# A change to a kernel

A Trainium2 kernel in Tile. Each change is traced through the code before it is run; then its result is given, and at the end why.

## The inputs

From the reference program:

~~~python
D_MODEL = 2048
BATCH = 1
SEQ = 256
DEPTH = 2
CTX_LEN = 256
GRID_W = 64
W_A = 1024
HEAD_DIM = 64
N_HEADS = W_A // HEAD_DIM
W_B = 1024
POOL_WINDOWS = (2, 4, 8, 16)
N_POOL_GROUPS = len(POOL_WINDOWS)
POOL_GROUP_W = W_B // N_POOL_GROUPS
R_DECAY = 64
R_ICLR = 64
R_VRES = 32
NORM_EPS = 1e-6
GN_EPS = HEAD_DIM * 1e-5
OFF_RKV = 0
OFF_POOL = OFF_RKV + 3 * W_A
OFF_GATE_A = OFF_POOL + W_B
OFF_GATE_B = OFF_GATE_A + W_A
OFF_DECAY = OFF_GATE_B + W_B
OFF_ICLR = OFF_DECAY + 2 * R_DECAY
OFF_MERGE = OFF_ICLR + 2 * R_ICLR
IN_WIDTH = OFF_MERGE + 2 * D_MODEL
kernel_name = 'hybrid_bi_rwkv7_multipool_prefix_dit'
_drawn_inputs = setup_inputs
def setup_inputs(seed: int = 0) -> dict:
    key = jax.random.key(seed)
    ks = jax.random.split(key, 32)
    f32 = jnp.float32
    def nrm(k, shape, scale):
        return jax.random.normal(k, shape, f32) * scale
    L = DEPTH
    return {
        'x': nrm(ks[0], (BATCH, SEQ, D_MODEL), 1.0),
        'c': nrm(ks[1], (BATCH, D_MODEL), 1.0),
        'ctx': nrm(ks[2], (BATCH, CTX_LEN, D_MODEL), 1.0),
        'c_ctx': nrm(ks[3], (D_MODEL,), 1.0),
        'ada_w': nrm(ks[4], (L, D_MODEL, 3 * D_MODEL), 0.5 * D_MODEL ** -0.5),
        'ada_b': nrm(ks[5], (L, 3 * D_MODEL), 0.02),
        'norm_g': 1.0 + nrm(ks[6], (L, D_MODEL), 0.02),
        'w_in': nrm(ks[7], (L, D_MODEL, IN_WIDTH), D_MODEL ** -0.5),
        'tok_mu': jax.random.uniform(ks[8], (L, 3, W_A), f32),
        'decay_w0': jax.random.uniform(ks[9], (L, 2, W_A), f32, -5.0, 0.0),
        'decay_lora_b': nrm(ks[10], (L, 2, R_DECAY, W_A), 0.1 * R_DECAY ** -0.5),
        'iclr_a0': nrm(ks[11], (L, 2, W_A), 0.1),
        'iclr_lora_b': nrm(ks[12], (L, 2, R_ICLR, W_A), 0.1 * R_ICLR ** -0.5),
        'key_k': 0.85 + nrm(ks[13], (L, W_A), 0.05),
        'key_a': 1.0 + nrm(ks[14], (L, 2, W_A), 0.05),
        'bonus_rk': nrm(ks[15], (L, 2, N_HEADS, HEAD_DIM), 0.1),
        'gn_w': 1.0 + nrm(ks[16], (L, W_A), 0.02),
        'gn_b': nrm(ks[17], (L, W_A), 0.02),
        'vres_v0': nrm(ks[18], (L - 1, W_A), 0.1),
        'vres_lora_a': nrm(ks[19], (L - 1, D_MODEL, R_VRES), D_MODEL ** -0.5),
        'vres_lora_b': nrm(ks[20], (L - 1, R_VRES, W_A), 0.1 * R_VRES ** -0.5),
        'pool_w': nrm(ks[21], (L, N_POOL_GROUPS, POOL_GROUP_W, POOL_GROUP_W), POOL_GROUP_W ** -0.5),
        'pool_scale': 1.0 + nrm(ks[22], (L, W_B), 0.05),
        'w_out_a': nrm(ks[23], (L, W_A, D_MODEL), W_A ** -0.5),
        'w_out_b': nrm(ks[24], (L, W_B, D_MODEL), W_B ** -0.5),
        'w_out': nrm(ks[25], (L, D_MODEL, D_MODEL), D_MODEL ** -0.5),
        'final_g': 1.0 + nrm(ks[26], (D_MODEL,), 0.02),
    }
def setup_inputs(seed=0):
    import zlib
    import numpy as np
    out = dict(_drawn_inputs(seed))
    spreads = {}
    factors = {'ada_b': 3.12,
     'norm_g': 7.306,
     'decay_lora_b': 64.0,
     'iclr_a0': 8.0,
     'iclr_lora_b': 7.015,
     'key_k': 162.94,
     'key_a': 5.403,
     'gn_w': 200.0,
     'gn_b': 200.0,
     'vres_v0': 8.0,
     'vres_lora_a': 8.0,
     'vres_lora_b': 8.0,
     'pool_scale': 42.892,
     'final_g': 24.3,
     'ctx': 4.738,
     'c_ctx': 8.0,
     'decay_w0': 2.918}
    for name, (base, spread) in spreads.items():
        noise = np.random.default_rng([zlib.crc32(name.encode()), seed]).standard_normal(out[name].shape)
        drawn = base * np.exp(spread * noise) if base else spread * noise
        out[name] = jnp.asarray(drawn.astype(out[name].dtype))
    for name, factor in factors.items():
        out[name] = (out[name] * factor).astype(out[name].dtype)
    return out
~~~

## The kernel

This version passes the check below. Parts that the changes do not touch are left out, as marked.

~~~python
from contextlib import ExitStack
import concourse.bass as bass
import concourse.tile as tile
from concourse import mybir
from concourse._compat import with_exitstack
F32 = mybir.dt.float32
R32 = mybir.dt.float32r
I32 = mybir.dt.int32
F16 = mybir.dt.float16
U8 = mybir.dt.uint8
AF = mybir.ActivationFunctionType
ALU = mybir.AluOpType
L = 2
D = 2048
KD = D // 128
T = 512
TC = 256
NP = 8
CDEC = 0.6065306597126334
NORM_EPS = 1e-6
GN_EPS = 64 * 1e-5
SW = 3
WAIT, NEAR = 500.0, 1
LN2 = 0.6931471805599453
SC = 1024.0
WR, WH, LA, SA = 3, 3, 6, 3
NS, SL = 2, 1000
NU = (0, 1)
ZD = (0, 0)
N1, LA0, G0, LAG = 2, 20, 2, 4
AH, PACE, MG = 400.0, 600.0, (1000.0, 600.0)
V_MU, V_W0, V_A0, V_KK, V_KA, V_RK = 0, 24, 40, 56, 64, 80
V_GNW, V_GNB, V_PS, V_V0, V_NG, V_AB = 96, 104, 112, 120, 128, 144
NV = 192
X_OMU, X_HW0, X_HKA, X_OKA, X_HGN = 0, 24, 56, 72, 88
NX = 120
C_ID, C_PC, C_CB, C_END = 0, 128, 192, 208
M_CM, M_BO, M_MM, M_END = 0, 128, 256, 768
# ... lines 39 to 57 left out
):
    nc = tc.nc
    PS = bass.MemoryType.PSUM
    const = ctx.enter_context(tc.tile_pool(name="const", bufs=1))
    xn_p = ctx.enter_context(tc.tile_pool(name="xn", bufs=1))
    wr_p = ctx.enter_context(tc.tile_pool(name="wr", bufs=WR))
    wh_p = ctx.enter_context(tc.tile_pool(name="wh", bufs=WH))
    wl_p = ctx.enter_context(tc.tile_pool(name="wl", bufs=WH))
    dr_p = ctx.enter_context(tc.tile_pool(name="dr", bufs=1, space=bass.MemoryType.DRAM))
    pmm = ctx.enter_context(tc.tile_pool(name="pmm", bufs=2, space=PS))
    piv = ctx.enter_context(tc.tile_pool(name="piv", bufs=3, space=PS))
    pch = ctx.enter_context(tc.tile_pool(name="pch", bufs=2, space=PS))
    py = ctx.enter_context(tc.tile_pool(name="py", bufs=1, space=PS))
    d_vf = [dr_p.tile([128, T], F32, name=f"d_vf{p}") for p in range(NP)]
    d_mg = [[dr_p.tile([128, T], F32, name=f"d_mg{i}_{f}") for f in range(KD)] for i in range(2)]
    d_m1 = [dr_p.tile([128, T], F32, name=f"d_m1_{f}") for f in range(KD)]
    d_ya = [dr_p.tile([128, T], F32, name=f"d_ya{p}") for p in range(NP)]
    d_ga = [dr_p.tile([128, T], F32, name=f"d_ga{p}") for p in range(NP)]
    d_yb = [dr_p.tile([128, T], F32, name=f"d_yb{p}") for p in range(NP)]
    d_h1 = [dr_p.tile([128, TC], F32, name=f"d_h1_{f}") for f in range(KD)]
    cs_t = const.tile([128, C_CB], F32, name="cs_t")
    pm_t = const.tile([128, 6, 2, 64], U8, name="pm_t")
    ve_t = const.tile([128, L, NV], F32, name="ve_t")
    fg_t = const.tile([128, KD], F32, name="fg_t")
    vx_t = const.tile([128, L, NX], F32, name="vx_t")
    id16 = const.tile([128, 64], F16, name="id16")
    smask = const.tile([128, 528], F16, name="smask")
    mm16 = const.tile([128, 512], F16, name="mm16")
    cm_r = const.tile([128, 128], R32, name="cm_r")
    bo_r = const.tile([128, 128], R32, name="bo_r")
    rq_t = const.tile([128, 1], F32, name="rq_t")
    svp = const.tile([128, KD, 6], F32, name="svp")
    comb = const.tile([128, 8], F32, name="comb")
    modv = const.tile([128, L, 3, KD, 2], F32, name="modv")
    n16 = const.tile([128, 8, 128], F16, name="n16")
    nlo = const.tile([128, 8, 64], F16, name="nlo")
    zb = const.tile([128, 8, 64], F16, name="zb")
    ident = cs_t[:, C_ID:C_ID + 128]
    ada_r = const.tile([128, 256], F32, name="ada_r")
    mmask = mm16.rearrange("p (h d t) -> p h d t", h=2, d=2)
    V = lambda l, c: ve_t[:, l, c:c + 1]
    VX = lambda l, c: vx_t[:, l, c:c + 1]
    E = dict(pe=0.0, act=0.0, dve=0.0, pool=0.0, sp=0.0)
    rt, rd, old = {}, {}, {}
    def nm(ap):
        return ap.tensor.name
    def rdy(*aps):
        return max(rt.get(nm(a), 0.0) for a in aps)
    def clk(eng, cost, o, ins, lag=60.0):
        t = max(E[eng], rd.get(old.get(nm(o)), 0.0))
        for a in ins:
            t = max(t, rt.get(nm(a), 0.0))
        t += cost
        E[eng] = t
        rt[nm(o)] = t + lag
        for a in ins:
            rd[nm(a)] = t + lag
    class Slots:
        def __init__(self, pool, bufs=1):
            self.pool, self.bufs, self.h = pool, bufs, {}
        def tile(self, shape, dt, tag, name, bufs=None):
            t = self.pool.tile(shape, dt, tag=tag, name=name, **({} if bufs is None else dict(bufs=bufs)))
            n = bufs or self.bufs
            h = self.h.setdefault(tag, [])
            h.append(nm(t))
            if len(h) > n:
                old[nm(t)] = h.pop(0)
            return t
        def free(self, tag, n):
            h = self.h.get(tag, [])
            k = n - 1 - (self.bufs - len(h))
            return rd.get(h[k], 0.0) if k >= 0 else 0.0
    xn_p, py = Slots(xn_p), Slots(py)
    wr_p, wh_p, wl_p = Slots(wr_p, WR), Slots(wh_p, WH), Slots(wl_p, WH)
    pmm, piv, pch = Slots(pmm, 2), Slots(piv, 3), Slots(pch, 2)
    def psum(ap):
        return nm(ap).startswith("ps_")
    def size(ap):
        n = 1
        for s in ap.shape[1:]:
            n *= s
        return n
    def mm(out, lhsT, rhs, start=True, stop=True, dep=True):
        nc.tensor.matmul(out=out, lhsT=lhsT, rhs=rhs, start=start, stop=stop)
        n, m = size(rhs), size(lhsT)
        dt = lhsT.dtype
        if dt == F32:
            c = 110 if m <= 32 else 360 if n < 32 else 1.6 * n if n > 64 else 190 if m > 64 else 78
        elif dt == R32:
            c = max(0.4225 * n, 109) + 75 * (kind[0] != dt)
        else:
            c = 28 if m > 64 else 18
        kind[0] = dt
        clk("pe", c, out, (lhsT, rhs) if dep else (), 200.0)
    kind = [R32]
    def act(out, in_, func=AF.Copy, scale=1.0, bias=None):
        kw = {} if bias is None else dict(bias=bias)
        nc.scalar.activation(out=out, in_=in_, func=func, scale=scale, **kw)
        c = (50 if psum(in_) else 90) + 0.84 * size(out) + 93 * ((not isinstance(scale, float)) + (bias is not None))
        clk("act", c, out, (in_,), 140.0)
    NE = ("pool", "pool")
    ENG = {"dve": nc.vector, "pool": nc.gpsimd}
    def tt(out, a, b, op, eng="dve"):
        ENG[eng].tensor_tensor(out=out, in0=a, in1=b, op=op)
        clk(eng, 65 + (1.05 if eng == "dve" else 2.0) * size(out), out, (a, b), 140.0)
    def stt(out, a, s, b, op0, op1):
        nc.vector.scalar_tensor_tensor(out=out, in0=a, scalar=s, in1=b, op0=op0, op1=op1)
        clk("dve", 65 + 1.05 * size(out), out, (a, b), 140.0)
    def ts(out, a, s1, op0, s2=None, op1=None, eng="dve"):
        kw = {} if op1 is None else dict(op1=op1)
        ENG[eng].tensor_scalar(out=out, in0=a, scalar1=s1, scalar2=s2, op0=op0, **kw)
        n = size(out)
        c = 75 + 1.8 * n if eng == "pool" else 120 + 0.95 * n if psum(a) else 60 + 0.52 * n if n > 300 else 75 + 0.65 * n
        clk(eng, c, out, (a,), 140.0)
    def cp(out, a, eng="dve"):
        ENG[eng].tensor_copy(out=out, in_=a)
        clk(eng, 50 + (0.7 if eng == "dve" else 3.8) * size(out), out, (a,), 140.0)
    def soft(t):
        return max(t, E["dve"] - PACE, E["act"] - PACE)
    def rsqrt(x, y, c):
        act(y, x.bitcast(I32), AF.Exp, -0.5 * LN2 / 2.0 ** 23, rq_t)
        for _ in range(2):
            yield rdy(y) - AH
            act(c, y, AF.Square)
            yield rdy(c) - AH
            stt(c, c, -0.5, x, ALU.mult, ALU.mult)
            stt(y, c, 1.5, y, ALU.add, ALU.mult)
    late, pend, fins = [], [], []
    def flush_fins(n):
        while len(fins) > n:
            late.remove(fins[0])
            fins[0][1]()
    def later(t, fn):
        x = (t, fn)
        late.append(x)
        return x
    def do_late(force=False):
        i = 0
        while i < len(late):
            if force or late[i][0] <= E["pe"]:
                late.pop(i)[1]()
            else:
                i += 1
    def flush(tag=None, dram=None):
        for e in list(pend):
            if (tag is None and dram is None) or (tag and e[0] == tag) or (dram and e[1] == dram):
                late.remove(e[2])
                e[2][1]()
    def store(out, in_, tag):
        def fn():
            nc.scalar.dma_start(out=out, in_=in_)
            E["act"] = max(E["act"], rt.get(nm(in_), 0.0)) + 60
            rd[nm(in_)] = E["act"] + 2200
            pend.remove(e)
        e = [tag, nm(out), None]
        pend.append(e)
        e[2] = later(rdy(in_) + 200, fn)
    def load(out, in_, eng=None):
        flush(dram=nm(in_))
        (eng or nc.sync).dma_start(out=out, in_=in_)
        rt[nm(out)] = max(E["pe"], E["sp"], rd.get(old.get(nm(out)), 0.0)) + 3500
    class Pool:
        def __init__(self, name):
            self.cm = tc.tile_pool(name=name, bufs=1, reuse_waits="tile")
            self.p = Slots(self.cm.__enter__())
        def tile(self, shape, dt, tag, name, bufs=1):
            flush(tag)
            return self.p.tile(shape, dt, tag=tag, name=name, bufs=bufs)
        def close(self):
            flush()
            self.cm.__exit__(None, None, None)
    def split(raw, hi, lo, eng="dve"):
        act(hi, raw)
        tt(lo, raw, hi, ALU.subtract, eng)
    xh, xl, hn = [None] * KD, [None] * KD, [None] * KD
    def xtile(x, k, dt, name):
        return xn_p.tile([128, T], dt, tag=f"x{x}{k}", name=name)
    def setup():
        tmp = lambda shape, k, name: xn_p.tile(shape, F32, tag=f"xh{k}", name=name)
# ... lines 237 to 276 left out
    class Unit:
        def __init__(self, chunks, steps, pre=None, post=None, need=None, raw=False, ready=None, hold=None):
            self.chunks, self.steps, self.pre, self.post, self.need = chunks, steps, pre, post, need
            for c in chunks:
                c.setdefault("raw", raw)
                if "grp" not in c:
                    c.update(grp=dict(src=c["src"]), sl=None)
            self.ready, self.hold, self.tail = ready, hold, False
    def zipped(a, b):
        na, nb = len(a.chunks), len(b.chunks)
        order = sorted([((i + 0.5) / na, 0, i) for i in range(na)] + [((i + 0.5) / nb, 1, i) for i in range(nb)])
        pos = {(w, i): j for j, (_, w, i) in enumerate(order)}
        steps = [(pos[w, i], f) for w, u in ((0, a), (1, b)) for i, f in u.steps]
        def pre():
            for u in (a, b):
                if u.pre:
                    u.pre()
        def post():
            for u in (a, b):
                if u.post:
                    u.post()
        return Unit([(a, b)[w].chunks[i] for _, w, i in order], steps, pre, post, a.need, False, a.ready, a.hold)
    class Main:
        def __init__(self):
            self.q1, self.q2 = [], []
            self.seq = []
            self.li = self.si = self.ti = self.mi = 0
            self.la = LA
            self.wide = None
        def slots(self, sh):
            return (wh_p.tile(sh, R32, tag="wh", name="whi"), wl_p.tile(sh, R32, tag="wl", name="wlo"))
        def more(self, p, hs, ls):
            n = [0]
            def get(sh):
                i = n[0] % (WH + len(hs))
                n[0] += 1
                if i < WH:
                    return self.slots(sh)
                (th, bh), (tl, bl) = hs[i - WH], ls[i - WH]
                return (p.tile(sh, R32, tag=th, name="whi", bufs=bh), p.tile(sh, R32, tag=tl, name="wlo", bufs=bl))
            self.wide, self.sw = get, WH + len(hs)
        def empty(self):
            return not (self.q1 or self.q2) and self.mi >= len(self.seq)
# ... lines 320 to 333 left out
        def ahead(self):
            while self.li < self.mi + self.la + (self.sw if self.wide else 0):
# ... lines 336 to 339 left out
                if "t" not in g:
# ... lines 341 to 343 left out
                    else:
# ... lines 345 to 348 left out
                        r = wr_p.tile(list(src.shape), F32, tag="wr", name="wr")
# ... lines 350 to 371 left out
        def time(self):
            self.ahead()
            if self.mi >= len(self.seq):
                return None
            c = self.seq[self.mi]
            u = c["u"]
            if c["first"] and c["pos"] == 0 and u.ready and not u.ready():
                return None
            if c["last"] and c["pos"] == len(c["steps"]) and u.need and not u.need():
                return None
            return rdy(c["r"]) if c["raw"] else rdy(c["h"], c["l"])
        def step(self):
# ... lines 384 to 391 left out
            if c["pos"] == len(c["steps"]):
# ... lines 393 to 396 left out
                for k in ("r", "h", "l"):
                    c.pop(k, None)
                self.mi += 1
    M = Main()
    def pieces(src, load, ck, **kw):
        out = []
        for i in range(0, src.shape[1], load):
            g = dict(src=src[:, i:i + load], **kw)
            out += [dict(src=src[:, j:j + ck], grp=g, sl=slice(j - i, j - i + ck)) for j in range(i, i + load, ck)]
        return out
    def proj(src, nk, rhs, ts_, post, ck=4, **kw):
        st = {}
        n = ts_.stop - ts_.start
        def pre():
            st["ps"] = pmm.tile([128, T], F32, tag="mm", name="ps_mm")
        def mk(k):
            def step(c):
                ps = st["ps"][:, 0:n]
                rh, rl = rhs(k)
                q = k % ck
                mm(ps, c["h"][:, q, :], rh[:, ts_], start=(k == 0), stop=False)
                mm(ps, c["h"][:, q, :], rl[:, ts_], start=False, stop=False)
                mm(ps, c["l"][:, q, :], rh[:, ts_], start=False, stop=(k == nk - 1))
            return (k // ck, step)
        return Unit(pieces(src, 2 * ck, ck), [mk(k) for k in range(nk)], pre, lambda: post(st["ps"][:, 0:n]), **kw)
    gens = []
    pace = lambda: max(E["dve"], E["act"]) - PACE
    def due(x):
        return max(x[0], piv.free("iv", x[1])) if isinstance(x, tuple) else x
    def run():
        while True:
            do_late()
            best, bt, held = None, None, True
            for g in gens:
                while g[1] is None:
# ... lines 432 to 434 left out
                    held = False
                if g[1] == "end" or g[1] is None:
                    continue
                t = due(g[1])
                if best is None or t < bt:
                    best, bt = g, t
                if t <= E["pe"]:
                    best, bt = g, t
                    break
            gens[:] = [g for g in gens if g[1] != "end"]
            if best is None or bt > E["pe"]:
                mt = M.time()
                if mt is not None and (best is None or max(mt, E["pe"]) <= bt):
                    for _ in range(NS):
                        M.step()
                        do_late()
                        mt = M.time()
                        if mt is None or mt > E["pe"] + SL:
                            break
                    continue
# ... lines 455 to 464 left out
        do_late(True)
    def ada_blocks(l, b0, n, after=None, pre0=None, bank=None, slot=None):
        st = {}
        return [ada_block(l, b0, i, n, st, after, pre0 if i == 0 else None, bank, slot) for i in range(n)]
    def ada_block(l, b0, i, n, st, after, pre0, bank, slot):
        b = b0 + i
        nr = 2 * n
        def pre():
            if pre0:
                pre0()
            if i == 0:
                pl, tg = bank or (pmm, "mm")
                st["ps"] = pl.tile([128, T], F32, tag=tg, name="ps_ada")
        def mk(j):
            def step(c):
                for g in range(4):
                    mm(st["ps"][32 * g:32 * g + nr, 0:256], svp[:, 4 * j + g, 2 - 2 * i:2 - 2 * i + nr],
                       c["r"][:, g, :], start=i == 0 and j == 0, stop=i == n - 1 and j == 3)
            return (j, step)
        def post():
            if i < n - 1:
                return
            flush_fins(0)
            for g in range(4):
                q = slice(32 * g, 32 * g + nr)
                if g % 2:
                    cp(ada_r[q], st["ps"][q, 0:256])
                else:
                    act(ada_r[q], st["ps"][q, 0:256])
            fins.append(later(rdy(ada_r), fin))
        def fin():
            fins.pop(0)
            ps = st["ps"][:, 256:256 + 4 * n].rearrange("p (h i c) -> p h i c", h=2, c=2)
            for h in range(2):
                mm(ps[:, h].rearrange("p i c -> p (i c)"), ada_r[:, h * 128:(h + 1) * 128], comb[:, 0:2 * n])
            bias = lambda o, m: ve_t[:, l, o:o + m].unsqueeze(2).to_broadcast([128, m, 2])
            if b0 < KD:
                tt(modv[:, l, 0, b0:b0 + n, :], ps[:, 0], bias(V_AB + b0, n), ALU.add)
                m = modv[:, l, 1, b0:b0 + n, :]
                tt(m, ps[:, 1], bias(V_AB + 16 + b0, n), ALU.add)
                stt(m, m, 1.0, bias(V_NG + b0, n), ALU.add, ALU.mult)
            else:
                f = 2 * (b0 - KD)
                m = modv[:, l, 2, f:f + 2 * n, :]
                tt(m.rearrange("p (i h) c -> p h i c", h=2), ps,
                   bias(V_AB + 32 + f, 2 * n).rearrange("p (i h) c -> p h i c", h=2), ALU.add)
                ts(m, m, 0.5, ALU.mult)
            if after:
                for x in range(b0, b0 + n):
                    after(x)
# ... lines 515 to 520 left out
    def norm_sum(acc, ncol, ones):
        nc.gpsimd.memset(ones, 1.0)
        ps = piv.tile([128, T], F32, tag="iv", name="ps_nrm")
        mm(ps[:, 0:ncol], ones, acc)
        return ps[:, 0:ncol]
    def rstd_of(ps, rs, x, c):
        ts(x, ps, 1.0 / D, ALU.mult, NORM_EPS, ALU.add)
        for _ in rsqrt(x, rs, c):
            pass
    def norm_apply(l, k, rs, t, x):
        tt(t, hn[k], rs, ALU.mult)
        for s in range(2):
            c = slice(s * TC, (s + 1) * TC)
            ts(x[:, c], t[:, c], modv[:, l, 1, k, s:s + 1], ALU.mult, modv[:, l, 0, k, s:s + 1], ALU.add, NE[s])
        def fin():
            xh[k] = xtile("h", k, R32, "xh")
            xl[k] = xtile("l", k, R32, "xl")
            split(x, xh[k], xl[k])
        later(rdy(x) - AH, fin)
    def phase_a(l):
        ap = Pool(f"a{l}")
# ... lines 542 to 546 left out
        fl = {"rkv": [0] * NP, "S": 0, "prep": [0] * NP, "mm": 0, "mid": {}, "inv": {}, "chain": {}, "gn": [0] * NP}
        rhs = lambda k: (xh[k], xl[k])
        win = lambda f: w_in[l, f]
        cur, keep = {}, {}
        mg = MG[l]
        nu = NU[l]
        def chk(hf, j, d):
            return hf * 4 + (j if d == 0 else 3 - j)
# ... lines 555 to 570 left out
        def post_lr(kind):
            def post(ps):
                S = [ap.tile([128, T], R32, tag=f"S{kind}{d}", name=f"S{kind}{d}") for d in range(2)]
                x = ap.tile([128, T], F32, tag="t", name="lr", bufs=2)
# ... lines 575 to 578 left out
                hi = ap.tile([128, T], R32, tag="t", name="lrh", bufs=2)
# ... lines 580 to 588 left out
        def post_vr(ps):
            S = ap.tile([128, T], R32, tag="Sv", name="Sv")
            act(S, ps)
            for q in (32, 96):
                t = ap.tile([128, T], F32, tag="ta", name="svt")
                act(t[q:q + 32], S[q:q + 32])
                tt(S[q:q + 32], ps[q:q + 32], t[q:q + 32], ALU.subtract)
            cur["Sv"] = S
            fl["S"] += 1
        def post_rkv(ci, p):
            def post(ps):
                n = ps.shape[-1]
                dst = ap.tile([128, n], F32, tag="rkv"[ci], name="rkv"[ci], bufs=2 if last or ci == 2 else 1)
                shift_mix(ps, ci, p, dst, T - n)
                keep["rkv"[ci], p] = dst
                if ci == 2 and not last:
                    store(d_vf[p], dst, "v")
                fl["rkv"][p] += 1
            return post
        def gate_evac(ps, g):
            act(g, ps, AF.Tanh, 0.5)
            stt(g, g, 1.0, ps, ALU.add, ALU.mult)
        def post_ga(p):
            def post(ps):
                g = ap.tile([128, nt], F32, tag="gth", name="ga")
                gate_evac(ps, g)
                store(d_ga[p][:, 0:nt], g, "gth")
            return post
        def post_pool(g, h):
            def post(ps):
                w = (2, 4, 8, 16)[g]
                o = 8 - w // 2
                W = 272
                ns = nt // TC
                a = ap.tile([128, ns, W], F32, tag="gth", name="pp")
                b = ap.tile([128, ns, W], F32, tag=f"pool{h}", name="pooled")
# ... lines 625 to 641 left out
        def post_gb(f):
            def post(ps):
                g = ap.tile([128, nt], F32, tag="gth", name="gb")
                gate_evac(ps, g)
                keep["gb"] = g
            return post
        def mix_unit(g, h):
            f = 2 * g + h
            st = {}
            def pre():
                st["ps"] = pmm.tile([128, T], F32, tag="mm", name="ps_mix")
            def step(c):
                for q in range(2):
                    mm(st["ps"][:, 0:nt].rearrange("p (s t) -> p s t", t=TC), c["r"][:, q, :], keep["pooled", q],
                       start=(q == 0), stop=(q == 1))
            def post():
                yb = keep["gb"]
                stt(yb, st["ps"][:, 0:nt], VX(l, X_HGN + 16 + f), yb, ALU.mult, ALU.mult)
                store(d_yb[f][:, 0:nt], yb, "gth")
            return Unit([dict(src=pool_w[l, f])], [(0, step)], pre, post, raw=True)
        def post_mg(i, f):
            def post(ps):
                th = ap.tile([128, nt], F32, tag="gth", name="mth")
                act(th, ps, AF.Tanh, 0.5)
                store(d_mg[i][f][:, 0:nt], th, "gth")
            return post
        def lora_load(p):
            lw = []
            for d in range(2):
                t = ap.tile([128, 2, 128], F32, tag="lw", name="lw", bufs=2)
                load(t, lora[l, p, :, d::2, :])
                lw.append(t)
            vw = None
            if last:
                vw = ap.tile([128, 128], F32, tag="vw", name="vw")
                load(vw, vlb[p])
            return lw, vw
        def prep():
            for p in range(NP):
                ld = lora_load(p)
                while ("r", p) not in keep or ("k", p) not in keep or fl["S"] < (3 if last else 2):
                    yield None
                while p >= 2 and not fl["gn"][p - 2]:
                    yield None
                yield from prep_pair(p, *ld)
                fl["prep"][p] = 1
        c8 = lambda x: x.rearrange("p (c t) -> p c t", t=64)
        def prep_pair(p, lw, vw):
            r, k = keep.pop(("r", p)), keep.pop(("k", p))
            kk = ap.tile([128, T], F32, tag="kk", name="kk")
            act(kk, k, AF.Copy, V(l, V_KK + p))
            sq = ap.tile([128, T], F32, tag="t", name="ksq", bufs=2)
            act(sq, kk, AF.Square)
            qh = ap.tile([128, T], R32, tag="t", name="kqh", bufs=2)
            sl = ap.tile([128, T], R32, tag="ta", name="kql")
            split(sq, qh, sl)
            yield mg + rdy(sl), 1
            ps = piv.tile([128, T], F32, tag="iv", name="ps_kk")
            mm(ps, bo_r, qh, stop=False)
            mm(ps, bo_r, sl, start=False)
            kx = ap.tile([128, T], F32, tag="t", name="kx", bufs=2)
            ts(kx, ps, 1e-24, ALU.max)
            kn = ap.tile([128, T], F32, tag="t", name="kn", bufs=2)
            def lsplit(d):
                lh = ap.tile([128, 2, 128], R32, tag="lh", name="lh")
                ll = ap.tile([128, 2, 128], R32, tag="ll", name="ll")
                split(lw[d], lh, ll)
                return lh, ll
            lhl = lsplit(0)
            yield from rsqrt(kx, kn, ap.tile([128, T], F32, tag="ta", name="kc"))
            tt(kk, kk, kn, ALU.mult)
            if last:
                while p >= 1 and not fl["mid"].get(p - 1):
                    yield None
                AR = [ap.tile([128, 2, 4, 1 + f, 64], F32, tag=f"AR{f}", name="AR", bufs=1 + f) for f in range(2)]
            else:
                AR = ap.tile([128, 2, 2, 4, 2, 64], F32, tag="AR", name="AR", bufs=2)
                AR = [AR[:, f] for f in range(2)]
            dend = ap.tile([128, 2, 8], F32, tag="dend", name="dend", bufs=2)
            bv = ap.tile([128, nt], F32, tag="bv", name="bv", bufs=2)
            BK = None
            for d in range(2):
                lh, ll = lhl
                yield mg + rdy(lh, ll), 2
                x65 = ap.tile([128, 8, 65], F32, tag="x65", name="x65")
# ... lines 727 to 729 left out
                ps = piv.tile([128, T], F32, tag="iv", name="ps_d")
# ... lines 731 to 733 left out
                ps2 = piv.tile([128, T], F32, tag="iv", name="ps_a")
                mm(ps2, lh[:, 1, :], cur["S1"][d], stop=False)
                mm(ps2, ll[:, 1, :], cur["S1"][d], start=False)
                ta = ap.tile([128, T], F32, tag="ta", name="ta")
                act(ta, ps2, AF.Tanh, 0.5, VX(l, X_HW0 + 16 + d * 8 + p))
                da = ap.tile([128, 8, 65], F32, tag="da", name="da")
# ... lines 740 to 754 left out
                b = ap.tile([128, T], F32, tag="t", name="bt", bufs=2)
# ... lines 756 to 775 left out
                if BK is None:
                    while p >= 1 and not fl["inv"].get((p - 1, 0 if last else 1)):
                        yield None
                    BK = [ap.tile([128, 2, 4, 2, 64], F32, tag="BK", name="BK", bufs=3 if last else 2) for _ in range(2)]
# ... lines 780 to 797 left out
            if last:
                vf = ap.tile([128, T], F32, tag="da", name="vf")
# ... lines 800 to 803 left out
            if last:
                vh = ap.tile([128, 128], R32, tag="lh", name="vh")
# ... lines 806 to 810 left out
                ps = piv.tile([128, T], F32, tag="iv", name="ps_vr")
                mm(ps, vh, cur["Sv"])
                th = ap.tile([128, T], F32, tag="t", name="vth", bufs=2)
# ... lines 814 to 818 left out
            bh = ap.tile([128, T], R32, tag="t", name="bh", bufs=2)
            bl = ap.tile([128, nt], R32, tag="ta", name="bl")
# ... lines 821 to 824 left out
            ps = piv.tile([128, T], F32, tag="iv", name="ps_b")
# ... lines 826 to 829 left out
        def inv(hfs, n16, nlo, zb):
            for p in range(NP):
                for hf in hfs:
                    while not fl["prep"][p]:
                        yield None
                    idx = p * 2 + hf
                    while fl["mm"] < idx or idx >= 2 and not fl["chain"].get((p - 1, hf)):
                        yield None
                    fl["mm"] = idx + 1
                    yield from inv_half(p, hf, n16, nlo, zb, hf if len(hfs) == 1 else 0)
        def inv_half(p, hf, n16, nlo, zb, u):
# ... lines 841 to 843 left out
            if last:
                MM = ap.tile([128, 2, 4, 2, w], F32, tag=f"MM{hf}", name="MM")
            else:
                MM = ap.tile([128, 2, 4, 2, 128], F32, tag="MM", name="MM", bufs=2)
            X = ap.tile([128, 8, 2, 64], F16, tag=f"Xi{u}", name="X")
            cp(X.rearrange("p i s t -> p (i s) t"), id16.unsqueeze(1).to_broadcast([128, 16, 64]))
            yield mg + rdy(BK, AR), 2
            for q in range(2):
                pm = [piv.tile([128, 2, 2, 128], F32, tag="iv", name="ps_M") for _ in range(2)]
# ... lines 853 to 878 left out
            def upd(lev, slot, dst, src, hs=slice(0, 128)):
                el = 1 << lev
                n = dst.shape[1]
                pat = "p i (n u l) -> p i n u l"
                kw = dict(u=2, l=el)
                u = 0 if slot == 0 else 1
                m = pm_t[hs, lev, slot, :].rearrange("p (n u l) -> p n u l", u=2, l=el)[:, :, u, :]
                m = m.unsqueeze(1).to_broadcast([dst.shape[0], n, 32 // el, el])
                nc.vector.copy_predicated(
                    dst.rearrange(pat, **kw)[:, :, :, u, :], m, src.rearrange(pat, **kw)[:, :, :, u, :])
                clk("dve", 70 + 32 * n, dst, (src,), 140.0)
            yield mg + rn, 1
            ps = piv.tile([128, 8, 64], F32, tag="iv", name="ps_Z")
# ... lines 892 to 908 left out
            for lev in range(1, 6):
                yield mg + rdy(X), 1
                ps = piv.tile([128, 8, 64], F32, tag="iv", name="ps_Z")
# ... lines 912 to 915 left out
                for q in range(2):
                    pw = piv.tile([128, 4, 2, 64], F32, tag="iv", name="ps_W")
# ... lines 918 to 941 left out
            ps = piv.tile([128, 4, 2, 64], F32, tag="iv", name="ps_R")
# ... lines 943 to 948 left out
            R = nlo.rearrange("p (j d) t -> p j d t", d=2)
# ... lines 950 to 952 left out
            ps = piv.tile([128, 4, 2, 64], F32, tag="iv", name="ps_X")
# ... lines 954 to 957 left out
            X1 = ap.tile([128, 4, 2, 64], F32, tag="X1", name="X1", bufs=2)
            stt(X1, Xt, 2 * SC, ps, ALU.mult, ALU.add)
            def wait():
                idx = p * 2 + hf - 1
                while idx >= 0 and not fl["chain"].get((idx // 2, idx % 2)):
                    yield None
# ... lines 964 to 966 left out
            BKt = ap.tile([128, 4, 2, 128], F32, tag="BKt", name="BKt", bufs=1 + last)
            for q in range(2):
                ps = piv.tile([128, 2, 2, 128], F32, tag="iv", name="ps_T")
# ... lines 970 to 978 left out
            ps = pch.tile([128, 4, 64], F32, tag="ch", name="ps_V")
# ... lines 980 to 983 left out
            VS = ap.tile([128, 4, 2, 2, 64], F32, tag="VS", name="VS")
# ... lines 985 to 990 left out
        def chain():
            for p in range(NP):
                st = {"P": None, "y0": [True, True]}
                for hf in range(2):
                    while not fl["inv"].get((p, hf)):
                        yield None
                    while hf == (1 if last else 0) and p and not fl["gn"][p - 1]:
                        yield None
                    yield from chain_half(p, hf, st)
                    fl["chain"][p, hf] = 1
                keep["Y", p] = st["Y"]
        def chain_half(p, hf, st):
# ... lines 1003 to 1005 left out
            for j in range(4):
                jj = hf * 4 + j
                fin = jj == 7
                PV = SV = VS[:, j]
                if st["P"] is None:
                    P = ap.tile([128, 2, 64], F32, tag="P", name="P", bufs=2)
                    nc.gpsimd.memset(P, 0.0)
                    st["P"] = P
                P = st["P"]
# ... lines 1015 to 1021 left out
                pz = pch.tile([128, 2, 64], F32, tag="ch", name="ps_z")
# ... lines 1023 to 1026 left out
                Zs = ap.tile([128, 2, 64], F32, tag="Zs", name="Zs")
                act(Zs, pz)
                yield mg + rdy(Zs, X1)
                pa = pch.tile([128, 2, 64], F32, tag="ch", name="ps_a")
# ... lines 1031 to 1035 left out
                if not fin:
                    Pd = ap.tile([128, 2, 64], F32, tag="Zs", name="Pd")
# ... lines 1038 to 1041 left out
                if yes and "Y" not in st:
                    st["Y"] = py.tile([128, T], F32, tag="y", name="ps_y")
                Y = st.get("Y")
# ... lines 1045 to 1052 left out
                if not fin:
                    pp = pch.tile([128, 2, 64], F32, tag="ch", name="ps_p")
# ... lines 1055 to 1058 left out
                    Pn = ap.tile([128, 2, 64], F32, tag="P", name="P", bufs=2)
# ... lines 1060 to 1070 left out
        def gnorm():
            for p in range(NP):
                while ("Y", p) not in keep:
                    yield None
                Y = keep.pop(("Y", p))[:, 0:nt]
                yield rdy(Y)
                yh = ap.tile([128, nt], R32, tag="g0", name="yh")
                yl = ap.tile([128, nt], R32, tag="g1", name="yl")
# ... lines 1079 to 1081 left out
                pc = piv.tile([128, T], F32, tag="iv", name="ps_c")
                mm(pc[:, 0:nt], cm_r, yh, stop=False)
                mm(pc[:, 0:nt], cm_r, yl, start=False)
                yc = ap.tile([128, nt], F32, tag="g2", name="yc")
                act(yc, pc[:, 0:nt])
                sq = ap.tile([128, nt], F32, tag="g0", name="gsq")
                act(sq, yc, AF.Square)
                qh = ap.tile([128, nt], R32, tag="g1", name="gqh")
                sl = ap.tile([128, nt], R32, tag="g3", name="gql")
                split(sq, qh, sl)
                yield mg + rdy(sl, qh), 1
                pv = piv.tile([128, T], F32, tag="iv", name="ps_v")
                mm(pv[:, 0:nt], bo_r, qh, stop=False)
                mm(pv[:, 0:nt], bo_r, sl, start=False)
                gx = ap.tile([128, nt], F32, tag="g0", name="gx")
                ts(gx, pv[:, 0:nt], 1.0 / 64, ALU.mult, GN_EPS, ALU.add)
                rs = ap.tile([128, nt], F32, tag="g1", name="grs")
                yield from rsqrt(gx, rs, ap.tile([128, nt], F32, tag="g3", name="gc"))
                tt(yc, yc, rs, ALU.mult)
                ga = ap.tile([128, nt], F32, tag="g0", name="gal")
# ... lines 1102 to 1122 left out
        def parts(x, p, y):
            h, lo = (xtile(x, p + 8 * i, R32, "y" + x)[:, 0:nt] for i in range(2))
            split(y, h, lo)
            keep["y" + x][p] = (h, lo)
        def open_y():
# ... lines 1128 to 1133 left out
            for i in range(len(todo) + 3):
                if i < len(todo):
                    if i >= 4:
                        yield rd[nm(ys[i - 4])] - WAIT
                    y = ap.tile([128, nt], F32, tag=("r", "k", "x65", "da")[i % 4], name="ldp",
# ... lines 1139 to 1146 left out
        def load_g(f):
            if f < KD:
                g = ap.tile([128, nt], F32, tag=("pool0", "pool1", "ta")[f % 3], name="th1")
                load(g, d_mg[1][f][:, 0:nt])
                keep["g1", f] = g
        def post_b(f):
            def post(ps):
                load_g(f + 2)
                tg = ("gth", "kk", "bv")[f % 3]
                m = ap.tile([128, nt], F32, tag=tg, name="m1", bufs=2 if tg == "bv" else 1)
                stt(m, keep.pop(("g1", f)), 1.0, ps, ALU.add, ALU.mult)
                store(d_m1[f][:, 0:nt], m, tg)
            return post
        def start_group(hook=None):
# ... lines 1161 to 1163 left out
            else:
                defs = [(full, post_lr(0)), (full, post_lr(1)), (full, post_rkv(1, 0)),
                        (full, post_rkv(2, 0)), (yts, post_rkv(0, 0)), (yts, post_ga(0))]
            pools = [(piv, "iv"), (piv, "iv"), (piv, "iv"), (pch, "ch"), (pch, "ch"), (py, "y")]
            pss = []
            units = []
            def posts():
                for (tsl, po), ps in zip(defs, pss):
                    po(ps[:, 0:tsl.stop - tsl.start])
                    yield pace()
            for k in range(KD):
                def mk(i, k=k):
                    def step(c):
                        if not pss:
                            pss.extend(pl.tile([128, T], F32, tag=tg, name="ps_st") for pl, tg in pools)
                        for j in range(3):
                            f = 3 * i + j
                            tsl = defs[f][0]
                            ps = pss[f][:, 0:tsl.stop - tsl.start]
                            w = slice(j * 128, (j + 1) * 128)
                            mm(ps, c["h"][:, w], xh[k][:, tsl], start=(k == 0), stop=False)
                            mm(ps, c["h"][:, w], xl[k][:, tsl], start=False, stop=False)
                            mm(ps, c["l"][:, w], xh[k][:, tsl], start=False, stop=(k == KD - 1))
                    return (i, step)
# ... lines 1188 to 1191 left out
                    def post():
                        gens.insert(0, [posts(), None])
                ch = pieces(w_st[l, k], 768, 384)
                if hook:
                    ch[0]["hook"] = lambda k=k: hook(k)
                units.append(Unit(ch, [mk(0), mk(1)], pre, post))
            return units
        def order():
            for p in range(1, NP):
                nd = (lambda p=p: fl["prep"][p - 2] if p > 1 else fl["rkv"][0] == 3) if last else (lambda p=p: fl["prep"][p - 1])
                nv = (lambda p=p: fl["rkv"][0] == 3 if p == 1 else fl["inv"].get((p - 2, 1)))
                M.q1.append(proj(win(8 + p), KD, rhs, full, post_rkv(1, p), need=nd))
                M.q1.append(proj(win(p), KD, rhs, yts, post_rkv(0, p), need=nd))
                M.q1.append(proj(win(16 + p), KD, rhs, full, post_rkv(2, p), need=nv))
            if nu:
                b16 = ap.tile([128, 8, 128], F16, tag="n16", name="n16b")
                nc.gpsimd.memset(b16, 0.0)
                bzb = ap.tile([128, 8, 64], F16, tag="zb", name="zbb")
                blo = ap.tile([128, 8, 64], F16, tag="nlo", name="nlob")
# ... lines 1211 to 1214 left out
        def fillers(ada):
            q = []
            for p in range(0 if last else 1, NP):
                q.append(proj(win(32 + p), KD, rhs, yts, post_ga(p)))
            for g in range(4):
                for h in range(2):
                    q.append(proj(win(24 + 2 * g + h), KD, rhs, yts, post_pool(g, h)))
                for h in range(2):
                    q.append(proj(win(40 + 2 * g + h), KD, rhs, yts, post_gb(2 * g + h)))
                    q.append(mix_unit(g, h))
            for f in range(KD):
                for i in (1, 0):
                    u = proj(win(50 + 16 * i + f), KD, rhs, yts, post_mg(i, f))
                    q.append(zipped(u, ada.pop(0)) if i and ada else u)
            return q
        def tail(ada):
            free = lambda: not M.q1
            for u in ada:
                u.hold, u.tail = free, True
            q = list(ada)
            for f in range(KD):
                u = proj(w_b[l, f], NP, lambda k: keep["yh"][k], slice(0, nt), post_b(f), hold=free,
                         ready=lambda: "open" in keep)
                u.tail = True
                if f == 0:
                    pre0 = u.pre
                    def pre():
                        load_g(0)
                        load_g(1)
                        pre0()
                    u.pre = pre
                q.append(u)
            return q
        return dict(ap=ap, order=order, start_group=start_group, fillers=fillers, tail=tail, keep=keep, fl=fl)
    def phase_b(l, A, hsrc, extra):
        last = l == L - 1
# ... lines 1251 to 1253 left out
        keep, hq, B = {}, {}, {}
        yl = lambda: A()["keep"].get("yl")
        def ldg(f):
            if f < KD:
                g = B["p"].tile([128, nt], F32, tag="g0", name="th0", bufs=3)
                m = B["p"].tile([128, nt], F32, tag="m1", name="m1", bufs=3)
                load(g, d_mg[0][f][:, ts_])
                load(m, d_m1[f][:, ts_])
                keep["g", f] = (g, m)
        def post_a(f):
            def post(ps):
                ldg(f + 2)
                g, m1 = keep.pop(("g", f))
                m = B["p"].tile([128, nt], F32, tag="m0", name="m0", bufs=2)
                stt(m, g, 1.0, ps, ALU.add, ALU.mult)
                tt(m, m, m1, ALU.add)
                h, lo = B["h"][:, f, :], B["l"][:, f, :]
                act(h, m)
                if f < KD - 1:
                    later(rdy(h) - AH, lambda: tt(lo, m, h, ALU.subtract))
                else:
                    tt(lo, m, h, ALU.subtract)
            return post
        def ldh(f):
            if f < KD:
                h = B["p"].tile([128, nt], F32, tag="g0", name="hl", bufs=3)
                load(h, hsrc(f))
                hq[f] = h
        def post_o(f):
            def post(ps):
                ldh(f + 2)
                h = hq.pop(f)
                o = hn[f] = xtile("l", f, F32, "hn")[:, ts_]
                for s in range(2 - nt // TC, 2):
                    c = slice(s * TC - t0, s * TC - t0 + TC)
                    stt(o[:, c], ps[:, c], modv[:, l, 2, f, s:s + 1], h[:, c], ALU.mult, ALU.add)
                sq = B["p"].tile([128, nt], F32, tag="m0", name="sq", bufs=2)
# ... lines 1291 to 1301 left out
        for f in range(KD):
            u = proj(w_a[l, f], NP, lambda k: yl()[k], ts_, post_a(f))
            if f == 0:
                def pre(pre0=u.pre):
                    A()["ap"].close()
                    B["p"] = Pool(f"b{l}")
                    M.more(B["p"], [("wh", SW)] * SW, [("wl", SW)] * SW)
                    for x in "hl":
                        B[x] = B["p"].tile([128, KD, nt], R32, tag="mg" + x, name="mg" + x)
                    B["acc"] = B["p"].tile([128, nt], F32, tag="acc", name="acc")
                    ldg(0)
                    ldg(1)
                    pre0()
                u.pre = pre
                u.ready = lambda: yl() and all(yl())
            q.append(u)
        for f in range(KD):
            u = proj(w_o[l, f], KD, lambda k: (B["h"][:, k, :], B["l"][:, k, :]), ts_, post_o(f))
            if f == 0:
                def pre(pre0=u.pre):
                    ldh(0)
                    ldh(1)
                    pre0()
                u.pre = pre
            e = extra(f)
            q.append(zipped(u, e) if e else u)
        return q, B
    with tc.manual_schedule():
        setup()
        A = [phase_a(0), None]
        ap = A[0]["ap"]
        acc = ap.tile([128, T], F32, tag="ta", name="acc")
        rs = ap.tile([128, T], F32, tag="da", name="rs")
        def tmp2(ap):
            return [ap.tile([128, T], F32, tag=tg, name="rs" + tg, bufs=n) for tg, n in (("t", 2), ("kk", 1))]
        def norm0():
            for k in range(KD):
                sq = ap.tile([128, T], F32, tag="t", name="sq", bufs=2)
                act(sq, hn[k], AF.Square)
                if k == 0:
                    cp(acc, sq)
                else:
                    tt(acc, acc, sq, ALU.add)
        def after0(k):
            norm_apply(0, k, rs, ap.tile([128, T], F32, tag="t", name="nt", bufs=2),
                       ap.tile([128, T], F32, tag="kk", name="nx"))
        nbig = [0]
        def big(shape):
            nbig[0] += 1
            return ap.tile(shape, F32, tag=("AR", "MM")[nbig[0] % 2], name="wbig", bufs=2)
        def usual():
            M.la = LA
            M.wide = None
        M.la = LA0
        norm0()
        grp = A[0]["start_group"]()
        for b in range(0, KD, G0):
            us = ada_blocks(0, b, G0, after0,
                            (lambda: rstd_of(norm_sum(acc, T, ap.tile([128, 128], F32, tag="P", name="ones", bufs=2)), rs, *tmp2(ap))) if b == 0 else None, slot=big)
            for i, u in enumerate(us):
                M.q2.append(zipped(grp[b + i - LAG], u) if b + i >= LAG else u)
        M.q2 += grp[KD - LAG:]
        grp[KD - 4].pre = usual
        M.more(ap, [("BK", 2), ("BK", 2), ("g0", 1)], [("BKt", 1), ("VS", 1), ("g1", 1)])
        M.q2 += A[0]["fillers"](sum((ada_blocks(0, KD + j, 1) for j in range(6)), []))
        M.q2 += A[0]["tail"](ada_blocks(0, 22, 2))
        ada1 = sum((ada_blocks(1, b, 2, bank=(piv, "iv")) for b in range(0, KD, 2)), [])
        qb, B0 = phase_b(0, lambda: A[0], lambda f: hT[f], lambda f: ada1[f])
        M.q2 += qb
        def to_1():
            ps = norm_sum(B0["acc"], T, B0["p"].tile([128, 128], F32, tag="m1", name="ones", bufs=3))
            M.wide = None
            B0["p"].close()
            a = A[1] = phase_a(1)
            a["rs"] = a["ap"].tile([128, T], F32, tag="da", name="rs")
            rstd_of(ps, a["rs"], *tmp2(a["ap"]))
            M.q2 += a["start_group"](hook1)
            M.q2 += a["fillers"](sum((ada_blocks(1, KD + N1 + j, 1) for j in range(4)), []))
            M.q2 += a["tail"](ada_blocks(1, 22, 2))
            qb, B1 = phase_b(1, lambda: A[1], lambda f: d_h1[f], lambda f: None)
            M.q2 += qb
            A.append(B1)
        def hook1(k):
            ap = A[1]["ap"]
            for i in (0, 1) if k == 0 else (k + 1,) if k + 1 < KD else ():
                norm_apply(1, i, A[1]["rs"], ap.tile([128, T], F32, tag="t", name="nt", bufs=2),
                           ap.tile([128, T], F32, tag="kk", name="nx"))
        M.q2 += ada_blocks(1, KD, 2, pre0=to_1)
        run()
        B1 = A[2]
        rs = B1["p"].tile([128, TC], F32, tag="rs", name="rs")
        rstd_of(norm_sum(B1["acc"], TC, B1["p"].tile([128, 128], F32, tag="m1", name="ones", bufs=3)), rs, *(B1["p"].tile([128, TC], F32, tag="rs" + x, name="rs" + x) for x in "xc"))
# ... lines 1394 to 1397 left out
def _layout(x, c, ctx, c_ctx, ada_w, ada_b, norm_g, w_in, tok_mu, decay_w0, decay_lora_b, iclr_a0,
# ... lines 1399 to 1403 left out
    h = np.concatenate([ctx[0], x[0]], axis=0)
    a["hT"] = ac(h.T.reshape(KD, 128, T))
    cc = np.stack([c_ctx, c[0]], axis=-1)
    a["cv"] = ac(cc.reshape(KD, 128, 2).transpose(1, 0, 2))
# ... lines 1408 to 1411 left out
    a["ada_w"] = ac(blk)
    tiles = lambda w: ac(w.reshape(L, w.shape[1] // 128, 128, w.shape[2] // 128, 128).transpose(0, 3, 2, 1, 4))
    a["w_in"] = tiles(w_in)
    a["w_a"] = tiles(w_out_a)
# ... lines 1416 to 1420 left out
    va = np.tile(vres_lora_a[0], (1, 4))
    t = lambda l, f: w_in[l][:, f * 128:(f + 1) * 128]
    st = [np.concatenate([t(0, 48), t(0, 49), t(0, 8), t(0, 16), t(0, 0), t(0, 32)], axis=1),
          np.concatenate([t(1, 48), t(1, 49), va, t(1, 8), t(1, 16), t(1, 0)], axis=1)]
    a["w_st"] = ac(np.stack(st).reshape(L, KD, 128, 768))
    vb = np.tile(vres_lora_b[0], (4, 1))
# ... lines 1427 to 1430 left out
    for l in range(L):
# ... lines 1432 to 1434 left out
        cols += [v.reshape(-1, 128).T for v in vs]
    cols.append(final_g.reshape(-1, 128).T)
    a["vec"] = ac(np.concatenate(cols, axis=1))
    p = np.arange(128)
    cst = np.zeros((128, C_END + M_END), np.float32)
    cst[:, C_ID:C_ID + 128] = np.eye(128)
    same = (p[:, None] // 64) == (p[None, :] // 64)
# ... lines 1442 to 1475 left out
_ORDER = ["hT", "cv", "ada_w", "w_in", "w_st", "w_a", "w_b", "w_o", "lora", "vlb", "pool_w", "vec", "cst",
          "pmask"]
def kernel(**inputs):
# ... lines 1479 to 1484 left out
    for n in _ORDER:
        feed[f"in_{n}"] = arrays[n]
        args.append(nc.dram_tensor(f"in_{n}", arrays[n].shape, mybir.dt.from_np(arrays[n].dtype),
                                   kind="ExternalInput").ap())
    o = nc.dram_tensor("out_0", (KD, 128, TC), F32, kind="ExternalOutput").ap()
# ... lines 1490 to 1495 left out
~~~

## The check

Each version is built for the chip and then run in the instruction-level simulator with its race detector on. The run must end, and the outputs must be finite and agree with the reference within bounds. A version can fail by a data race, a semaphore race, a deadlock, NaN or inf, wrong values, a read of memory that it has not written, or a refusal by the build. The simulator fills memory that was never written with NaN and refuses most reads of bytes that still belong to an earlier tile. Tile gives a tile its slot at its first write; tiles of one tag take their slots in the order in which the code first writes them, while other ready work may be reordered; a deadlock over slots is found when the kernel is built.

## Change 1, to the kernel above

~~~diff
--- before.py
+++ after.py
@@ -491,7 +491,7 @@
                     cp(ada_r[q], st["ps"][q, 0:256])
                 else:
                     act(ada_r[q], st["ps"][q, 0:256])
-            fins.append(later(rdy(ada_r), fin))
+            fins.append(later(rdy(ada_r) + 1500, fin))
         def fin():
             fins.pop(0)
             ps = st["ps"][:, 256:256 + 4 * n].rearrange("p (h i c) -> p h i c", h=2, c=2)
@@ -519,7 +519,7 @@
             ch = pieces(w, 4, 4)
         return Unit(ch, [mk(j) for j in range(4)], pre, post, raw=True)
     def norm_sum(acc, ncol, ones):
-        nc.gpsimd.memset(ones, 1.0)
+        nc.vector.memset(ones, 1.0)
         ps = piv.tile([128, T], F32, tag="iv", name="ps_nrm")
         mm(ps[:, 0:ncol], ones, acc)
         return ps[:, 0:ncol]
@@ -1225,7 +1225,7 @@
             for f in range(KD):
                 for i in (1, 0):
                     u = proj(win(50 + 16 * i + f), KD, rhs, yts, post_mg(i, f))
-                    q.append(zipped(u, ada.pop(0)) if i and ada else u)
+                    q.append(zipped(u, ada.pop(0)) if (i or len(ada) > KD - f) and ada else u)
             return q
         def tail(ada):
             free = lambda: not M.q1
@@ -1363,10 +1363,10 @@
         M.q2 += grp[KD - LAG:]
         grp[KD - 4].pre = usual
         M.more(ap, [("BK", 2), ("BK", 2), ("g0", 1)], [("BKt", 1), ("VS", 1), ("g1", 1)])
-        M.q2 += A[0]["fillers"](sum((ada_blocks(0, KD + j, 1) for j in range(6)), []))
+        M.q2 += A[0]["fillers"](sum((ada_blocks(0, KD + j, 1) for j in range(6)), []) +
+                                sum((ada_blocks(1, j, 1) for j in range(KD)), []))
         M.q2 += A[0]["tail"](ada_blocks(0, 22, 2))
-        ada1 = sum((ada_blocks(1, b, 2, bank=(piv, "iv")) for b in range(0, KD, 2)), [])
-        qb, B0 = phase_b(0, lambda: A[0], lambda f: hT[f], lambda f: ada1[f])
+        qb, B0 = phase_b(0, lambda: A[0], lambda f: hT[f], lambda f: None)
         M.q2 += qb
         def to_1():
             ps = norm_sum(B0["acc"], T, B0["p"].tile([128, 128], F32, tag="m1", name="ones", bufs=3))
~~~

### Trace

1. Hunks in order.
- `fins.append(later(rdy(ada_r) + 1500, fin))`: `fin` is issued later on the model clock. It touches `ada_r` and the PSUM tile `ps_ada` (pool `pmm`, tag `mm`, two slots, or a given bank).
- `norm_sum`: the memset of `ones` moves from gpsimd to vector.
- `fillers`: the `i == 0` units may also take an ada unit, when `len(ada) > KD - f`.
- Layer 0 fillers receive 6 + 16 units. The 16 are `ada_blocks(1, j, 1)`, now in bank `mm` rather than `iv`.
- `phase_b(0)` receives `lambda f: None`; the list `ada1` is gone.

2. Memset: `ones` is an F32 SBUF tile of [128, 128]. VectorE may write it, and Tile orders the matmul that reads it. This closes.

3. Does the new single-block form compute what the pair form did? With n=1, i=0: `nr` = 2, and `svp[:, 4*j+g, 2:4]` is the stationary operand. At j=0 `start` is true, at j=3 `stop` is true. `fin` uses `comb[:, 0:2]` and columns 256:260 of the bank. For b0 < 16 it writes `modv[:, l, 0, b0:b0+1, :]` and the same slice of index 1. The layer 0 fillers already used n=1 for blocks 16 to 21, and the b0 branch depends only on b0. Each block therefore fills exactly its own k, provided it is queued.

4. Are all 22 units queued? Run the loop with `len(ada)` = 22.
- f=0: i=1 pops, 21 left; i=0 tests 21 > 16, pops, 20 left.
- f=1: 19; 19 > 15, pops, 18.
- f=2: 17; 17 > 14, pops, 16.
- f=3: 15; 15 > 13, pops, 14.
- f=4: 13; 13 > 12, pops, 12.
- f=5: 11; 11 > 11 is false.
- f=6: 10; 10 > 10 is false.
- f=10: i=1 leaves 6; 6 > 6 is false.
- f=15: i=1 leaves 1; 1 > 1 is false.
After the i=1 pop at f, only 15 - f further i=1 places exist, while the test compares with 16 - f. One unit stays in the local list. `pop(0)` takes from the front, so the survivor is the last: `ada_blocks(1, 15, 1)`.

5. Does another line queue block (1, 15)? `tail(ada_blocks(0, 22, 2))` is layer 0. `to_1` uses blocks 18 to 21 and then 22, 23 of layer 1. `M.q2 += ada_blocks(1, KD, 2, pre0=to_1)` covers 16 and 17. The old source, `ada1`, is removed. `fillers` returns `q` and drops the rest. No printed line creates the block again.

6. Who reads it? `hook1(k)` at k=14 calls `norm_apply(1, 15, ...)`. That executes `ts(x[:, c], t[:, c], modv[:, l, 1, k, s:s + 1], ALU.mult, modv[:, l, 0, k, s:s + 1], ALU.add, NE[s])` for l=1, k=15. The only printed writes of these elements are in `fin` of the absent unit. `modv` is one tile in the bufs=1 `const` pool. Its other slices are written, so it has its slot, and it never takes over an earlier tile's place in that pool. The unwritten bytes hold the NaN fill. `setup` is partly left out, and no printed line clears `modv`. The product and sum would rest on these never-written bytes, then `xh[15]` and `xl[15]`, then every layer 1 projection through k=15.

7. Does the 1500 delay endanger the `mm` slots? Consecutive zipped units now exist for f=0 to 4, each taking two of the two slots: p0 and a0, then p1 and a1. The first write of a1 must wait for `fin` of a0. If PE reaches that write first in program order, `fin`'s matmul stands behind it and neither can proceed. The proj chunk in front is 12 matmuls of about 216, near 2600 on the model clock. After the post, the last of the two DVE copies puts `rdy(ada_r)` near 800 if DVE is idle, and +1500 makes 2300. `flush_fins(0)` is called only in the ada `post`, too late for this. Other generators also advance `E["pe"]` in between, and `step` is partly left out. This deadlock is possible and not established.

8. Layer 1 fillers: four units, and i=0 tests 3 > 16, false; f=0 to 3 take all four. Layer 0 blocks 16 to 21 are at the front of the list and all queued. `zipped(u, e) if e else u` accepts None. These close.

9. Weighing: the missing block (1, 15) follows on every schedule. The slot cycle of step 7 would come earlier, at build, but rests on clock values and unseen lines. The forecast is NaN arising from the never-written scale and shift of feature block 15 in layer 1, with the slot deadlock as the second candidate.

Verdict before the run: it produces NaN or inf (chance of passing: 4 in 100).

### Result

The version deadlocked.

~~~text
DeadlockException: Deadlock detected!
Tile ps_ada_10853 (needed by I-10883, InstMatmult from kernel.py::141) is waiting for a slot of tag 'mm' of pool 'pmm' (bufs=2); all of that tag's slots are held by ps_ada_10616, ps_mm_10852.
Tile wr_10887 (needed by I-10888, InstDMACopy from kernel.py::351) is waiting for a slot of tag 'wr' (without tag= or offset=, a tile's tag is its name) of pool 'wr' (bufs=3); all of that tag's slots are held by wr_10784, wr_10839, wr_10871.
If the tiles on a line above must be live at the same time, raise bufs= for their tag or give some of them another tag.
  line 1490, in kernel: with tile.TileContext(nc) as tc:
~~~

## Trying a fix

Step 7 named this cycle: `ps_ada_10853` is the next unit's bank, while `ps_ada_10616` awaits its delayed `fin` and `ps_mm_10852` is the zipped projection. Issuing `fin` before that first write cures it. Step 4's leftover block (1, 15) is mended too, at the `fillers` test.

~~~diff
--- before.py
+++ after.py
@@ -478,4 +478,6 @@
         def mk(j):
             def step(c):
+                if n == 1 and j == 0:
+                    flush_fins(0)
                 for g in range(4):
                     mm(st["ps"][32 * g:32 * g + nr, 0:256], svp[:, 4 * j + g, 2 - 2 * i:2 - 2 * i + nr],
@@ -1226,5 +1228,5 @@
                 for i in (1, 0):
                     u = proj(win(50 + 16 * i + f), KD, rhs, yts, post_mg(i, f))
-                    q.append(zipped(u, ada.pop(0)) if (i or len(ada) > KD - f) and ada else u)
+                    q.append(zipped(u, ada.pop(0)) if (i or len(ada) >= KD - f) and ada else u)
             return q
         def tail(ada):
~~~

A single-block unit now issues the older `fin` ahead of its first bank write, so the old bank's last readers precede the wait. With `>=`, f=0 to 5 take twelve units and f=6 to 15 take ten: all 22. The remaining risk is a pair unit in `tail`: its `fin` must come due during the first `w_b` projection, before the second wants that slot. The model clock leaves a margin there, so a pass is expected. Chance of passing: 85 in 100.

The patched version passed the check.

The build no longer deadlocks and the check passes; the patched version was not run on a chip. The patch cures the cycle for single-block units but may issue `fin` before its 1500 has passed, giving up that delay. The risk named above for the pair unit in `tail` does not follow. By the message a tile waits only while all slots of its tag are held, and at most one `fin` is pending, because each ada `post` that appends a `fin` first flushes the older one. A plain projection, or a pair (`n == 2`) as the printed lines place it, takes one `mm` slot, and the second `w_b` projection can take the one that the first frees after its `post`. So the second `w_b` projection need not wait for the pair's `fin`. The `>=` hunk was never tested alone.

## Why change 1 failed

Two slots, first writes in code order and PE's written order under `tc.manual_schedule()` decide the case; the first two come from the message and the stated Tile behaviour. In the passing kernel `fin` was due at `rdy(ada_r)`, and a plain `i == 0` projection of 48 matmuls stood between the fillers' zipped units, though no line forbade the cycle. The build stops while instructions are being ordered, so no program exists and nothing reaches a chip.

The trace in hindsight. Step 7 described the right cycle, and noted that `flush_fins(0)` "is called only in the ada `post`, too late for this". It then closed with "possible and not established", and step 9 ranked it below the NaN although a build failure is met first.

Its sum of 2600 against 2300 decided nothing either way. It left out the 75 for the dtype switch. It also left out `rd.get(old.get(nm(o)), 0.0)` in `clk`, which holds back the projection's first matmul, and any DVE backlog that moves `rdy(ada_r)`. What the printed code does show is that only clock values separated `fin` from the next first write, while the change added 1500 and, for f=0 to 4, left no plain projection between.

Steps 4 and 5 stand on recount: block (1, 15) is left over at f=15, since 1 > 1 is false. The resulting read of never-written memory was not seen in a run. The patched version lacks that fault: with `>= KD - f`, f=5 also pops in its `i == 0` place, leaving 10 units for the ten later `i == 1` places.

To carry over. When a deferred call holds the last uses of a PSUM tile and a change delays it or moves the tile's next user closer, look for a line that forces the call before the first write of that tag that finds all the other slots held by tiles still in use. If only an estimated clock separates them, rank the build deadlock ahead of any fault that needs a run.
